# A change to a kernel

A Trainium2 kernel in Tile for eight cores. Each change is traced through the code before it is run; then its result is given, and at the end why.

## The inputs

From the reference program:

~~~python
D_MODEL = 1024
BATCH = 1
SEQ = 2048
DEPTH = 1
MIX_WIDTH = D_MODEL
ATT_WIDTH = MIX_WIDTH // 2
RWKV_WIDTH = MIX_WIDTH - ATT_WIDTH
HD_ATT = 64
H_ATT = ATT_WIDTH // HD_ATT
HD_RWKV = 64
H_RWKV = RWKV_WIDTH // HD_RWKV
Q_LORA = 256
KV_LATENT = 128
IDX_HEADS = 8
IDX_DIM = 64
TOPK_MAX = 256
Q_BLOCK = 128
NUM_BUCKETS = 32
MAX_DISTANCE = 128
DECAY_LORA = 64
AAA_LORA = 64
GATE_LORA = 160
GN_EPS = 64e-5
ATT_COLS = Q_LORA + KV_LATENT + IDX_DIM + IDX_HEADS
RWKV_COLS = 3 * RWKV_WIDTH + DECAY_LORA + AAA_LORA + GATE_LORA
IN_COLS = ATT_COLS + RWKV_COLS
D_FF = -(-8 * D_MODEL // 768) * 256
NORM_EPS = 1e-6
kernel_name = "hybrid_dsa_rwkv7_sandwich_adaln"
~~~

The reference program's inputs, by name, type and shape, before any split over the cores:

~~~text
x: bfloat16 [1, 2048, 1024]
c: bfloat16 [1, 1024]
rel_bias: bfloat16 [32, 8]
ada_w: bfloat16 [1, 1024, 6144]
ada_b: bfloat16 [1, 6144]
mix_pre_norm: bfloat16 [1, 1024]
mix_post_norm: bfloat16 [1, 1024]
ffn_pre_norm: bfloat16 [1, 1024]
ffn_post_norm: bfloat16 [1, 1024]
w_in: bfloat16 [1, 1024, 2280]
q_norm: bfloat16 [1, 256]
w_uq: bfloat16 [1, 256, 8, 64]
w_idx_q: bfloat16 [1, 256, 8, 64]
kv_norm: bfloat16 [1, 128]
idx_k_norm: bfloat16 [1, 64]
w_uk: bfloat16 [1, 8, 128, 64]
w_uv: bfloat16 [1, 8, 128, 64]
mu_shift: bfloat16 [1, 1824]
w0: bfloat16 [1, 512]
w_decay_up: bfloat16 [1, 64, 512]
a0: bfloat16 [1, 512]
w_aaa_up: bfloat16 [1, 64, 512]
w_gate_up: bfloat16 [1, 160, 512]
k_k: bfloat16 [1, 512]
k_a: bfloat16 [1, 512]
r_k: bfloat16 [1, 8, 64]
ln_x_gain: bfloat16 [1, 512]
ln_x_bias: bfloat16 [1, 512]
w_out: bfloat16 [1, 1024, 1024]
w_ffn_gate: bfloat16 [1, 1024, 2816]
w_ffn_up: bfloat16 [1, 1024, 2816]
w_ffn_down: bfloat16 [1, 2816, 1024]
~~~

## The kernel

This version passes the check below. Parts that the changes do not touch are left out, as marked.

~~~python
import contextlib
import ml_dtypes
import numpy as np
import concourse.bass as bass
import concourse.tile as tile
from concourse import mybir
from concourse.kernels.custom_comms.mesh import tile_mesh_allgather_device, tile_mesh_alltoall_device
F32 = mybir.dt.float32
BF = mybir.dt.bfloat16
FH = mybir.dt.float16
FR = mybir.dt.float32r
AF = mybir.ActivationFunctionType
OP = mybir.AluOpType
AX = mybir.AxisListType
GROUPS = [list(range(8))]
ALL8 = ("core_a", "core_b", "hbm")
NBIS = 13
DFF = 2816
NFT = DFF // 128
def input_shard_spec():
    return {"ada_w": (None, None, ALL8), "ada_b": (None, ALL8)}
def _t5_bucket(rel):
    nf = np.maximum(rel, 1).astype(np.float32)
    large = 16 + (np.log(nf / np.float32(16)) / np.float32(np.log(8.0)) * np.float32(16)).astype(np.int32)
    return np.where(rel < 16, rel, np.minimum(large, 31))
def _consts():
    p = np.arange(128)
    hh, ii = p // 16, p % 16
    cols = {}
    cols["ident"] = np.eye(128)
    dup = np.zeros((128, 128))
    dup[p % 64, p] = 1
    cols["dup"] = dup
    cols["blk1"] = blk = (p[:, None] // 64 == p[None] // 64).astype(np.float64)
    cols["mlow"] = blk * (p[:, None] > p[None])
    cols["mup"] = blk * (p[:, None] < p[None])
    cols["mupi"] = blk * (p[:, None] <= p[None])
    D = np.zeros((128, 8, 128))
    for j in range(8):
        D[p, j, 16 * j + ii] = 1
    cols["D"] = D.reshape(128, 1024)
    cols["R"] = D.transpose(2, 1, 0).reshape(128, 1024)
    E = np.zeros((128, 16))
    E[p, p % 16] = 1
    cols["E"] = E
    F = np.zeros((128, 8))
    F[p, p // 16] = 1
    cols["F"] = F
    hs = np.zeros((128, 2))
    hs[p, p // 64] = 1
    cols["hsel"] = hs
    sel = np.zeros((128, 2, 64))
    for par in range(2):
        sel[64 * par + np.arange(64), par, np.arange(64)] = 1
    cols["sel"] = sel.reshape(128, 128)
    cols["ones"] = np.ones((128, 128))
    off, n = {}, 0
    for k, v in cols.items():
        off[k] = (n, v.shape[1])
        n += v.shape[1]
    arr = np.concatenate(list(cols.values()), 1).astype(np.float32)
    return arr, off
class Arena:
    def __init__(self, pool, base, size):
        self.pool, self.cur, self.end, self.tags = pool, base, base + size, {}
    def __call__(self, shape, dt, name, tag=None, bufs=1, size=0):
        tag = tag or name
        if tag not in self.tags:
            n = mybir.dt.size(dt)
            for d in shape[1:]:
                n *= d
            n = max(size, (n + 31) // 32 * 32)
            self.tags[tag] = self.cur, bufs
            self.cur += n * bufs
            assert self.cur <= self.end, (name, self.cur, self.end)
        off, bufs = self.tags[tag]
        return self.pool.tile(shape, dt, name=name, tag=tag, bufs=bufs, offset=off)
def kernel(tc, ins, outs):
    with contextlib.ExitStack() as es:
        _kernel(tc, ins, outs, es)
def _kernel(tc, ins, outs, es):
    nc = tc.nc
    pid = nc.partition_id()
    V, S, G, PE = nc.vector, nc.scalar, nc.gpsimd, nc.tensor
    dma = nc.sync.dma_start
    def mm(out, lhsT, rhs, start, stop):
        PE.matmul(out, lhsT, rhs, start=start, stop=stop, skip_group_check=True)
    carr, coff = _consts()
    cdram = nc.inline_tensor(carr.astype(ml_dtypes.bfloat16), name="kconst_b")
    c32 = np.zeros((128, 54), np.float32)
    c32[:, :16] = np.arange(16)
    c32[:, 16:48] = 2.0 ** -np.arange(32)
    c32[:, 48:54] = [256.0, 1536.5, 1.0, -1.0, 0.0, 1.0]
    cdram32 = nc.inline_tensor(c32, name="kconst_f")
    rtab = np.zeros((8, 128, 2), np.float32)
    for r in range(8):
        rtab[r, :, 0] = r
        rtab[r, :, 1] = float(r > 0)
    rdram = nc.inline_tensor(rtab, name="kconst_r")
    v = np.arange(383)
    rel = 255 - v
    oh = np.zeros((32, 383), np.float32)
    oh[_t5_bucket(np.maximum(rel, 0)), v] = 1
    oh[31, :] -= 1
    ohdram = nc.inline_tensor(oh.astype(ml_dtypes.bfloat16), name="kconst_oh")
    big = es.enter_context(tc.sbuf_pool(name="big", bufs=1))
    pp = es.enter_context(tc.psum_pool(name="pp", bufs=1))
    KB = 1024
    cp = Arena(big, 0 * KB, 44 * KB)
    attw = Arena(big, 44 * KB, 28 * KB)
    qsE = Arena(big, 72 * KB, 12 * KB)
    qs = Arena(big, 84 * KB, 56 * KB)
    qsB = Arena(big, 178 * KB, 28 * KB)
    rkA = Arena(big, 72 * KB, 8 * KB)
    rkB = Arena(big, 80 * KB, 28 * KB)
    rkP = Arena(big, 80 * KB, 8 * KB)
    rkC = Arena(big, 92 * KB, 16 * KB)
    scA = Arena(big, 108 * KB, 32 * KB)
    early = Arena(big, 140 * KB, 38 * KB)
    ew = Arena(big, 178 * KB, 12 * KB)
    ixS = Arena(big, 116 * KB, 8 * KB)
    ixr = Arena(big, 124 * KB, 4 * KB)
    ck = Arena(big, 194 * KB, 12 * KB)
    cr = Arena(big, 140 * KB, 28 * KB)
    cs = Arena(big, 168 * KB, 30 * KB)
    wk2 = Arena(big, 128 * KB, 12 * KB)
    fwA = Arena(big, 140 * KB, 25 * KB)
    fwX = Arena(big, 108 * KB, 16 * KB)
    fwW = Arena(big, 165 * KB, 40 * KB)
    fwD = Arena(big, 72 * KB, 55 * KB)
    fwO = Arena(big, 165 * KB, 32 * KB)
    PSB = {"ps": (0, 4), "wide": (0, 2), "acc": (8192, 1), "tp": (10240, 1), "r": (12288, 2), "acc2": (12288, 1), "tp2": (14336, 1)}
    def ps(tag="ps", dt=F32):
        off, bufs = PSB[tag]
        n = (512 if dt == F32 else 1024) * (2 if tag == "wide" else 1)
        return pp.tile([128, n], dt, name="ps_" + tag, tag=tag, bufs=bufs, offset=off)
    pos = {}
    def load_rows(part, dst, names, q):
        n = 0
        for name in names:
            src = ins[name]
            if len(src.shape) == 3:
                src = src.rearrange("o h d -> o (h d)")
            ln = src.shape[1]
            full, rem = ln // 128, ln % 128
            if full:
                q.dma_start(out=dst[n:n + full, :], in_=src[:, 0:full * 128].rearrange("o (a p) -> (o a) p", p=128))
            if rem:
                q.dma_start(out=dst[n + full:n + full + 1, 0:rem], in_=src[:, full * 128:ln])
            pos[name] = (part, n)
            n += full + (1 if rem else 0)
        return n
    tabw = cp([1, 8], F32, "tabw")
    V.memset(tabw[:], 0.0)
    S.activation(tabw[:, 0:1], tabw[:, 1:2], AF.Exp)
    crow = cp([14, 128], BF, "crow")
    load_rows(0, crow, ["c", "ada_b"], nc.scalar)
    kb = cp([128, carr.shape[1]], BF, "kb")
    nc.scalar.dma_start(out=kb[:, 0:256], in_=cdram[:, 0:256])
    ada = qs([128, 8, 768], BF, "ada")
    adv = ins["ada_w"][0].rearrange("(k p) c -> p k c", p=128)
    for kt in range(0, 8, 2):
        dma(out=ada[:, kt:kt + 2, :], in_=adv[:, kt:kt + 2, :])
    vrow = [cp([128, 128], BF, f"vrow{i}") for i in range(2)]
    for i in range(2):
        G.memset(vrow[i][:], 0.0)
    load_rows(0, vrow[0], ["mix_pre_norm", "idx_k_norm", "kv_norm", "q_norm"], nc.sync)
    xc = qs([128, 2, 1024], BF, "xc")
    xi = cp([128, 2, 1024], BF, "xi")
    xcv = ins["x"].rearrange("o (r t p) d -> p (o r) t d", r=8, t=2)
    xiv = ins["x"].rearrange("o (t q r) d -> q t (o r) d", t=2, r=8)
    for t in range(2):
        dma(out=xc[:, t, :], in_=xcv[:, bass.ds(pid, 1), t, :].rearrange("q o d -> q (o d)"))
    watt = qs([128, 8, 464], BF, "watt")
    win = ins["w_in"][0].rearrange("(k p) c -> p k c", p=128)
    for kt in range(0, 8, 4):
        dma(out=watt[:, kt:kt + 4, 8:464], in_=win[:, kt:kt + 4, 0:456])
    for t in range(2):
        dma(out=xi[:, t, :], in_=xiv[:, t, bass.ds(pid, 1), :].rearrange("q o d -> q (o d)"))
    kf = cp([128, c32.shape[1]], F32, "kf")
    dma(out=kf[:], in_=cdram32[:, :])
    rt = cp([128, 2], F32, "rt")
    dma(out=rt[:], in_=rdram[bass.ds(pid, 1), :, :].rearrange("o p c -> p (o c)"))
    xp = cp([8, 128], BF, "xp")
    dma(out=xp[:], in_=ins["x"][0, bass.ds((pid * 256 + 2047) % 2048, 1), :].rearrange("o (a p) -> (o a) p", p=128))
    wuq = qsE([128, 2, 512], BF, "wuq")
    wuk = qsE([128, 8, 64], BF, "wuk")
    rb = qsE([32, 8], BF, "rb")
    ohw = qsE([32, 376], BF, "ohw")
    rbw = qsE([32, 16 * 129], BF, "rbw")
    V.memset(rbw[:], 0.0)
    ones32 = cp([128, 128], F32, "ones32")
    V.memset(ones32[:], 1.0)
    wiq = qs([128, 2, 512], BF, "wiq")
    wrk = early([128, 8, 1824], BF, "wrk")
    wdu = early([128, 512], BF, "wdu")
    wgu = early([128, 2, 512], BF, "wgu")
    wuv = attw([128, 8, 64], BF, "wuv")
    def K(name):
        a, n = coff[name]
        return kb[:, a:a + n]
    identb = K("ident")
    id32 = cp([128, 128], F32, "id32")
    V.tensor_copy(id32[:], identb)
    ident32 = id32[:]
    ident16 = cp([128, 128], FH, "ident16")
    V.tensor_copy(ident16[:], identb)
    smask = cp([128, 1024], BF, "smask")
    G.memset(smask[:], 1.0)
    G.memset(smask[:].rearrange("p (c t) -> p c t", t=64)[:, :, 0], 0.0)
    nhalf = cp([128, 16], F32, "nhalf")
    G.memset(nhalf[:], -0.5)
    def rsqrt(out, in_):
        n = 1
        for d in in_.shape[1:]:
            n *= d
        G.tensor_tensor(out, in_, nhalf[:in_.shape[0], :n], op=OP.pow)
    def C(name, i=0, n=1):
        part, o = pos[name]
        return cv[:, 128 * part + o + i:128 * part + o + i + n]
    def row_stat(src, npart, ncol, inv_n, eps, out, tag):
        junk = cp([128, 1024], BF, "junk", bufs=1)
        S.activation(junk[:npart, :ncol], src, AF.Square, accum_out=out)
        V.tensor_scalar(out, out, inv_n, eps, op0=OP.mult, op1=OP.add)
        rsqrt(out, out)
    def rst(tag="rs", bufs=4):
        return cp([128, 1], F32, tag, bufs=bufs)
    def norm_x(xt, tag):
        rs = rst(tag, 1)
        row_stat(xt, 128, 1024, 1.0 / 1024, 1e-6, rs[:], tag)
        xn = qsB([128, 1024], F32, "xn" + tag)
        V.tensor_scalar(xn[:], xt, rs[:], None, op0=OP.mult)
        return xn
    pst = ps("ps", BF)
    PE.transpose(pst[:, :14], crow[:], identb[0:14, 0:14])
    ccol = cp([128, 14], F32, "ccol")
    V.tensor_copy(ccol[:], pst[:, :14])
    th = cp([128, 8], F32, "th")
    S.activation(th[:], ccol[:, 0:8], AF.Tanh, scale=0.5)
    sc32 = cp([128, 8], F32, "sc32")
    V.scalar_tensor_tensor(sc32[:], th[:], 1.0, ccol[:, 0:8], op0=OP.add, op1=OP.mult)
    V.tensor_scalar(sc32[:], sc32[:], 0.5, None, op0=OP.mult)
    schl = cp([128, 8, 2], FH, "schl")
    V.tensor_copy(schl[:, :, 0], sc32[:])
    V.tensor_tensor(schl[:, :, 1], sc32[:], schl[:, :, 0], op=OP.subtract)
    psm = ps()
    for kt in range(8):
        for j in range(6):
            mm(psm[:, 2 * j:2 * j + 2], ada[:, kt, 128 * j:128 * j + 128], schl[:, kt, :], kt == 0 and j == 0, kt == 7)
    mod_my = cp([128, 6], F32, "mod_my")
    V.tensor_reduce(mod_my[:], psm[:, 0:12].rearrange("p (j t) -> p j t", t=2), axis=AX.X, op=OP.add)
    V.tensor_tensor(mod_my[:], mod_my[:], ccol[:, 8:14], op=OP.add)
    mod = cp([128, 8, 6], F32, "mod")
    tile_mesh_allgather_device(tc, mod[:], mod_my[:], "R p f -> S p R f", replica_groups=GROUPS)
    modv = mod[:].rearrange("p r j -> p (r j)")
    V.tensor_copy(wiq[0:1, 0, 0:8], mod[0:1, :, 0])
    V.tensor_copy(wuq[0:1, 0, 0:8], mod[0:1, :, 0])
    V.tensor_copy(wrk[0:1, 0:6, 0], mod[0:1, 0:6, 0])
    V.tensor_copy(kb[0:1, 256:264], mod[0:1, :, 0])
    load_rows(1, vrow[1], ["w0", "a0", "k_k", "k_a", "r_k", "ln_x_gain", "ln_x_bias", "mu_shift", "ffn_pre_norm", "mix_post_norm", "ffn_post_norm"], nc.sync)
    dma(out=wiq[:], in_=ins["w_idx_q"][0].rearrange("(k p) h d -> p k (h d)", p=128))
    dma(out=kb[:, 256:], in_=cdram[:, 256:])
    dma(out=wuq[:], in_=ins["w_uq"][0].rearrange("(k p) h d -> p k (h d)", p=128))
    dma(out=wuk[:], in_=ins["w_uk"][0].rearrange("h c d -> c h d"))
    dma(out=rb[:], in_=ins["rel_bias"][:, :])
    dma(out=ohw[:], in_=ohdram[:, bass.ds(7 - pid, 376)])
    for kt in range(6):
        dma(out=wrk[:, kt, :], in_=win[:, kt, 456:2280])
    cv = cp([128, 256], F32, "cv")
    cvb = cp([128, 16], BF, "cvb")
    def load_cv(part):
        pst2 = ps("tp", BF)
        PE.transpose(pst2[:, :128], vrow[part][:], identb)
        V.tensor_copy(cv[:, 128 * part:128 * part + 128], pst2[:, :128])
        if part == 0:
            V.tensor_copy(cvb[:], pst2[:, :16])
    load_cv(0)
    xns = {}
    for nm, xx in (("c", xc), ("i", xi)):
        for t in range(2):
            xns[nm, t] = norm_x(xx[:, t, :], nm + str(t))
    s_m = cp([128, 8], F32, "s_m")
    V.scalar_tensor_tensor(s_m[:], modv[:, 8:16], 1.0, C("mix_pre_norm", 0, 8), op0=OP.add, op1=OP.mult)
    hi_hi = qs([128, 8, 256], FH, "hi_hi")
    hi_lo = qsB([128, 8, 256], FH, "hi_lo")
    hc_hi = early([128, 8, 257], FH, "hc_hi")
    hc_lo = qsB([128, 8, 256], FH, "hc_lo")
    def norm_T(nm, hi, lo, coloff):
        for q in range(4):
            p = ps()
            for k in range(2):
                for t in range(2):
                    PE.transpose(p[:, 256 * k + 128 * t:256 * k + 128 * t + 128], xns[nm, t][:, 128 * (2 * q + k):128 * (2 * q + k) + 128], ident32)
            for k in range(2):
                kt = 2 * q + k
                h32 = qs([128, 256], F32, "h32", bufs=4)
                if kt % 4 != 3:
                    S.activation(h32[:], p[:, 256 * k:256 * k + 256], AF.Identity, bias=modv[:, kt:kt + 1], scale=s_m[:, kt:kt + 1])
                else:
                    V.tensor_scalar(h32[:], p[:, 256 * k:256 * k + 256], s_m[:, kt:kt + 1], modv[:, kt:kt + 1], op0=OP.mult, op1=OP.add)
                hs = hi[:, kt, coloff:coloff + 256]
                G.tensor_copy(hs, h32[:])
                V.tensor_tensor(lo[:, kt, :], h32[:], hs, op=OP.subtract)
    norm_T("c", hc_hi, hc_lo, 1)
    ikn = cp([128, 1], F32, "ikn")
    pik = ps("tp")
    mm(pik[:, 0:2], K("dup"), cvb[:, pos["idx_k_norm"][1]:pos["idx_k_norm"][1] + 2], True, True)
    V.tensor_copy(ikn[:], pik[:, 0:1])
    kv_my = qs([128, 768], FH, "kv_my")
    pkv = [ps("r"), ps("r")]
    for kt in range(8):
        for t in range(2):
            for lo in (0, 1):
                l = hc_lo[:, kt, 128 * t:128 * t + 128] if lo else hc_hi[:, kt, 1 + 128 * t:129 + 128 * t]
                mm(pkv[t][:, 0:192], l, watt[:, kt, 264:456], lo == 0 and kt == 0, lo == 1 and kt == 7)
    kss = cp([128, 4], F32, "kss")
    for t in range(2):
        junk = cp([128, 1024], BF, "junk", bufs=1)
        S.activation(junk[:, 0:64], pkv[t][:, 128:192], AF.Square, scale=0.125, accum_out=kss[:, 2 * t:2 * t + 1])
        S.activation(junk[:, 0:128], pkv[t][:, 0:128], AF.Square, scale=128.0 ** -0.5, accum_out=kss[:, 2 * t + 1:2 * t + 2])
    V.tensor_scalar(kss[:], kss[:], 1e-6, None, op0=OP.add)
    rsqrt(kss[:], kss[:])
    for t in range(2):
        p = pkv[t]
        ri, rk = kss[:, 2 * t:2 * t + 1], kss[:, 2 * t + 1:2 * t + 2]
        ikd = qs([128, 2, 64], F32, "ikd", bufs=2)
        V.tensor_scalar(ikd[:], p[:, 128:192].unsqueeze(1).to_broadcast([128, 2, 64]), ri, None, op0=OP.mult)
        V.tensor_scalar(kv_my[:, 256 + 128 * t:384 + 128 * t], p[:, 0:128], rk, None, op0=OP.mult)
        p2 = ps("acc")
        PE.transpose(p2[:, 0:128], ikd[:].rearrange("p a b -> p (a b)"), ident32)
        ik32 = qs([128, 128], F32, "ik32", bufs=2)
        S.activation(ik32[:], p2[:, 0:128], AF.Copy, scale=ikn[:])
        sl = kv_my[:, 512 + 128 * t:640 + 128 * t]
        V.tensor_copy(sl, ik32[:])
        V.tensor_tensor(sl[64:128], ik32[64:128, :], sl[64:128], op=OP.subtract)
        p3 = ps("tp", FH)
        PE.transpose(p3[:, 0:128], kv_my[:, 256 + 128 * t:384 + 128 * t], ident16[:])
        V.tensor_copy(kv_my[:, 128 * t:128 * t + 128], p3[:, 0:128])
    kvg = cp([128, 8, 768], FH, "kvg")
    tile_mesh_allgather_device(tc, kvg[:], kv_my[:], "R p f -> S p R f", replica_groups=GROUPS)
    for T in (wrk[0:1, 6:8, 0], wdu[0:1, 0:2], wgu[0:1, 0, 0:2], wuv[0:1, 0, 0:2]):
        G.tensor_copy(T, kvg[0:1, 7, 0:2])
    for kt in range(6, 8):
        dma(out=wrk[:, kt, :], in_=win[:, kt, 456:2280])
    dma(out=wdu[0:64, :], in_=ins["w_decay_up"][0])
    dma(out=wdu[64:128, :], in_=ins["w_aaa_up"][0])
    dma(out=wgu[:, 0, :], in_=ins["w_gate_up"][0, 0:128, :])
    dma(out=wgu[0:32, 1, :], in_=ins["w_gate_up"][0, 128:160, :])
    dma(out=wuv[:], in_=ins["w_uv"][0].rearrange("h c d -> c h d"))
    norm_T("i", hi_hi, hi_lo, 0)
    xpr = rst("xpr", 1)
    pxp = ps("r", BF)
    PE.transpose(pxp[:, 0:8], xp[:], identb[0:8, 0:8])
    xpT = cp([128, 8], F32, "xpT")
    V.tensor_copy(xpT[:], pxp[:, 0:8])
    xsq = cp([128, 8], F32, "xsq")
    V.tensor_tensor(xsq[:], xpT[:], xpT[:], op=OP.mult)
    pxs = ps("r")
    mm(pxs[:, 0:8], ones32[:], xsq[:], True, True)
    V.tensor_reduce(xpr[:], pxs[:, 0:8], axis=AX.X, op=OP.add)
    V.tensor_scalar(xpr[:], xpr[:], 1.0 / 1024, 1e-6, op0=OP.mult, op1=OP.add)
    rsqrt(xpr[:], xpr[:])
    V.tensor_scalar(xpT[:], xpT[:], xpr[:], None, op0=OP.mult)
    hp = cp([128, 8], F32, "hp")
    V.tensor_tensor(hp[:], xpT[:], s_m[:], op=OP.mult)
    V.tensor_tensor(hp[:], hp[:], modv[:, 0:8], op=OP.add)
    V.tensor_scalar(hc_hi[:, :, 0], hp[:], rt[:, 1:2], None, op0=OP.mult)
    V.tensor_copy(watt[:, :, 0:8], watt[:, :, 456:464])
    cq_hi = qsE([128, 2, 256], FH, "cq_hi")
    cq_lo = qs([128, 2, 256], FH, "cq_lo")
    iqT = attw([128, 2, 8, 128], FH, "iqT")
    iqlo = attw([64, 2, 8, 128], FH, "iqlo")
    qaT = attw([128, 2, 8, 128], FH, "qaT")
    kvg8 = cp([128, 1], F32, "kvg8")
    V.tensor_scalar(kvg8[:], C("kv_norm"), 0.125, None, op0=OP.mult)
    aiw = cp([128, 2, 8], F32, "aiw")
    sgs, cqns, ps0 = [], [], []
    for t in range(2):
        p = ps()
        ps0.append(p)
        for kt in range(8):
            for lo in (0, 1):
                l = (hi_lo if lo else hi_hi)[:, kt, 128 * t:128 * t + 128]
                mm(p[:, 0:264], l, watt[:, kt, 0:264], lo == 0 and kt == 0, lo == 1 and kt == 7)
    rqs = cp([128, 2], F32, "rqs")
    for t in range(2):
        junk = cp([128, 1024], BF, "junk", bufs=1)
        S.activation(junk[:, 0:256], ps0[t][:, 8:264], AF.Square, scale=1.0 / 16, accum_out=rqs[:, t:t + 1])
    V.tensor_scalar(rqs[:], rqs[:], 1e-6, None, op0=OP.add)
    rsqrt(rqs[:], rqs[:])
    for t in range(2):
        p = ps0[t]
        cqn = qs([128, 256], F32, "cqn", bufs=2)
        V.tensor_scalar(cqn[:], p[:, 8:264], rqs[:, t:t + 1], None, op0=OP.mult)
        cqns.append(cqn)
    for t in range(2):
        p5 = ps()
        for k in range(2):
            PE.transpose(p5[:, 128 * k:128 * k + 128], cqns[t][:, 128 * k:128 * k + 128], ident32)
        for k in range(2):
            cqT = qs([128, 128], F32, "cqT", bufs=4)
            V.tensor_scalar(cqT[:], p5[:, 128 * k:128 * k + 128], C("q_norm", k), None, op0=OP.mult)
            S.activation(cq_hi[:, k, 128 * t:128 * t + 128], p5[:, 128 * k:128 * k + 128], AF.Copy, scale=C("q_norm", k))
            V.tensor_tensor(cq_lo[:, k, 128 * t:128 * t + 128], cqT[:], cq_hi[:, k, 128 * t:128 * t + 128], op=OP.subtract)
        sg = cp([128, 8], F32, "sg", bufs=2)
        sgs.append(sg)
        V.tensor_scalar(sg[:], ps0[t][:, 0:8], 0.0, 2.0, op0=OP.is_ge, op1=OP.mult)
        V.tensor_scalar(sg[:], sg[:], -1.0, None, op0=OP.add)
        V.tensor_tensor(aiw[:, t, :], ps0[t][:, 0:8], sg[:], op=OP.mult)
    iq32s, iqhls, iqls = [], [], []
    for t in range(2):
        p6 = ps()
        for i, (a, k) in enumerate(((cq_hi, 0), (cq_hi, 1), (cq_lo, 0), (cq_lo, 1))):
            mm(p6[:], a[:, k, 128 * t:128 * t + 128], wiq[:, k, :], i == 0, i == 3)
        iq32 = qs([128, 8, 64], F32, "iq32", bufs=2)
        V.tensor_tensor(iq32[:], p6[:].rearrange("p (h d) -> p h d", h=8), aiw[:, t, :].unsqueeze(2).to_broadcast([128, 8, 64]), op=OP.mult)
        iqhl = qs([128, 8, 2, 64], FH, "iqhl", bufs=2)
        S.copy(iqhl[:], iq32[:].unsqueeze(2).to_broadcast([128, 8, 2, 64]))
        iql = qs([128, 8, 64], FH, "iql", bufs=2)
        V.tensor_tensor(iql[:], iq32[:], iqhl[:, :, 0, :], op=OP.subtract)
        iqhls.append(iqhl)
        iqls.append(iql)
    for t in range(2):
        p7 = ps("ps", FH)
        for h in range(8):
            PE.transpose(p7[:, 128 * h:128 * h + 128], iqhls[t][:, h].rearrange("p a b -> p (a b)"), ident16[:])
        S.copy(iqT[:, t].rearrange("p j (h i) -> p j h i", h=8), p7[:].rearrange("p (h j i) -> p j h i", h=8, j=8))
        p8 = ps("ps", FH)
        for h in range(8):
            PE.transpose(p8[0:64, 128 * h:128 * h + 128], iqls[t][:, h, :], ident16[:])
        V.tensor_copy(iqlo[:, t].rearrange("p j (h i) -> p j h i", h=8), p8[0:64].rearrange("p (h j i) -> p j h i", h=8, j=8))
    wukT = qsE([128, 4, 128], BF, "wukT")
    pw = ps("ps", BF)
    for a in range(4):
        PE.transpose(pw[:, 128 * a:128 * a + 128], wuk[:, 2 * a:2 * a + 2, :].rearrange("p h d -> p (h d)"), identb)
    S.copy(wukT[:].rearrange("p a c -> p (a c)"), pw[:, 0:512])
    for a in range(4):
        p = ps()
        for k in range(2):
            mm(p[:, 0:256], wuq[:, k, 128 * a:128 * a + 128], cq_hi[:, k, :], k == 0, k == 1)
        qT = qsE([128, 256], FH, "qT", bufs=2)
        S.copy(qT[:], p[:, 0:256])
        p2s = [ps(), ps()]
        for e in range(2):
            h = 2 * a + e
            mm(p2s[e][:, 0:256], wukT[64 * e:64 * e + 64, a, :], qT[64 * e:64 * e + 64, :], True, True)
            S.activation(qaT[:, :, :, 16 * h:16 * h + 16].rearrange("p t j i -> p (t j) i"), p2s[e][:, 0:256].rearrange("p (j i) -> p j i", i=16), AF.Copy, scale=kvg8[:])
    G.tensor_copy(rbw[:].rearrange("p (i x) -> p i x", x=129)[:, :, 0:128:16], rb[:].unsqueeze(1).to_broadcast([32, 16, 8]))
    pb = ps()
    for i in range(16):
        mm(pb[:, 0:256], rbw[:, 128 * i:128 * i + 128], ohw[:, 120 - 8 * i:376 - 8 * i], i == 0, i == 15)
    Bt = attw([128, 256], FH, "Bt")
    S.copy(Bt[:], pb[:, 0:256])
    def proj(i, m):
        p = ps("r")
        for kt in range(8):
            mm(p[:m, 0:257], wrk[:, kt, 128 * i:128 * i + m], hc_hi[:, kt, :], kt == 0, kt == 7)
        return p
    load_cv(1)
    omu = cp([128, 15], F32, "omu")
    V.tensor_scalar(omu[:], C("mu_shift", 0, 15), -1.0, 1.0, op0=OP.mult, op1=OP.add)
    def shifted(i, m, out):
        p = proj(i, m)
        s1 = ew([128, 257], F32, "s1", bufs=1)
        S.activation(s1[:m], p[:m, 0:257], AF.Copy, scale=C("mu_shift", i)[:m])
        V.scalar_tensor_tensor(out, p[:m, 1:257], omu[:m, i:i + 1], s1[:m, 0:256], op0=OP.mult, op1=OP.add)
    wa = early([128, 256], FH, "wa")
    shifted(12, 128, wa[:])
    S.activation(wa[0:64, :], wa[0:64, :], AF.Tanh)
    gd = early([128, 2, 256], FH, "gd")
    for i, m in ((0, 128), (1, 32)):
        shifted(13 + i, m, gd[:m, i, :])
        S.activation(gd[:m, i, :], gd[:m, i, :], AF.Tanh, scale=0.5)
        V.tensor_scalar(gd[:m, i, :], gd[:m, i, :], 0.5, 0.5, op0=OP.mult, op1=OP.add)
    A4 = [128, 4, 256]
    Rt = rkA(A4, BF, "Rt")
    Vt = ew(A4, BF, "Vt")
    gT = rkA(A4, BF, "gT")
    bv = rkA(A4, BF, "bv")
    tokV = rkA([128, 2, 4, 128], BF, "tokV")
    At, Kt, Btl, Kh, Bh = [ck(A4, BF, nm) for nm in ("At", "Kt", "Btl", "Kh", "Bh")]
    GC = cp([128, 4, 4], F32, "GC")
    hw0 = cp([128, 8], F32, "hw0")
    V.tensor_scalar(hw0[:, 0:4], C("w0", 0, 4), 0.5, None, op0=OP.mult)
    V.tensor_scalar(hw0[:, 4:8], C("a0", 0, 4), 0.5, None, op0=OP.mult)
    ka = cp([128, 8], F32, "ka")
    V.tensor_scalar(ka[:, 0:4], C("k_a", 0, 4), 0.5, None, op0=OP.mult)
    V.tensor_scalar(ka[:, 4:8], C("k_a", 0, 4), -0.5, 1.0, op0=OP.mult, op1=OP.add)
    CD = -0.5 * float(np.exp(-0.5))
    k_ = ew(A4, FH, "k_")
    kk = ew(A4, FH, "kk")
    kk2 = ew(A4, BF, "kk2", tag="kk2")
    tha = ew(A4, FH, "tha")
    ld = rkB(A4, F32, "ld")
    L = rkB(A4, F32, "L")
    lp = rkB(A4, F32, "lp")
    Gf = rkB(A4, BF, "Gf")
    Gi = rkB(A4, BF, "Gi")
    Gp = rkB(A4, BF, "Gp")
    r_ = rkB(A4, FH, "r_")
    t1 = rkB(A4, FH, "t1")
    k2 = rkB(A4, FH, "k2")
    bb = rkB(A4, FH, "bb")
    rkk = rkB(A4, BF, "rkk")
    pnt = ps("r")
    for a in range(4):
        shifted(4 + a, 128, k_[:, a, :])
        V.tensor_scalar(kk[:, a, :], k_[:, a, :], C("k_k", a), None, op0=OP.mult)
        S.activation(kk2[:, a, :], kk[:, a, :], AF.Square)
        for t in range(2):
            mm(pnt[:, 8 * t + 2 * a:8 * t + 2 * a + 2], kk2[:, a, 128 * t:128 * t + 128], K("hsel"), True, True)
    ninv = cp([128, 16], F32, "ninv")
    V.tensor_scalar(ninv[:], pnt[:, 0:16], 1e-24, None, op0=OP.max)
    rsqrt(ninv[:], ninv[:])
    nex = ew([128, 16, 64], FH, "nex", tag="kk2")
    G.tensor_scalar(ninv[:], ninv[:], -1.0, None, op0=OP.mult)
    G.tensor_copy(nex[:], ninv[:].unsqueeze(2).to_broadcast([128, 16, 64]))
    for a in range(4):
        pz = ps("r")
        mm(pz[:, 0:256], wdu[0:64, 128 * a:128 * a + 128], wa[0:64, :], True, True)
        S.activation(ld[:, a, :], pz[:, 0:256], AF.Tanh, scale=0.5, bias=hw0[:, a:a + 1])
        pa = ps("r")
        mm(pa[:, 0:256], wdu[64:128, 128 * a:128 * a + 128], wa[64:128, :], True, True)
        S.activation(tha[:, a, :], pa[:, 0:256], AF.Tanh, scale=0.5, bias=hw0[:, 4 + a:5 + a])
        V.tensor_scalar(t1[:, a, :], tha[:, a, :], ka[:, a:a + 1], ka[:, 4 + a:5 + a], op0=OP.mult, op1=OP.add)
    f2 = lambda T: T[:].rearrange("p a t -> p (a t)")
    V.tensor_scalar(f2(ld), f2(ld), CD, CD, op0=OP.mult, op1=OP.add)
    V.tensor_tensor_scan(f2(L), smask[:], f2(ld), 0.0, op0=OP.mult, op1=OP.add)
    S.activation(f2(Gf), f2(L), AF.Exp)
    S.activation(f2(Gi), f2(L), AF.Exp, scale=-1.0)
    G.tensor_tensor(f2(lp), f2(L), f2(ld), op=OP.subtract)
    S.activation(f2(Gp), f2(lp), AF.Exp)
    S.activation(GC[:], L[:].rearrange("p a (c t) -> p a c t", t=64)[:, :, :, 63], AF.Exp)
    V.tensor_tensor(f2(k2), f2(k_), f2(t1), op=OP.mult)
    V.tensor_scalar(f2(tha), f2(tha), -0.5, -0.5, op0=OP.mult, op1=OP.add)
    for a in range(4):
        shifted(a, 128, r_[:, a, :])
    for a in range(4):
        shifted(8 + a, 128, Vt[:, a, :])
    for half in range(2):
        pkn = ps("r")
        for a in (2 * half, 2 * half + 1):
# ... lines 543 to 547 left out
    V.tensor_tensor(f2(bb), f2(kk), f2(tha), op=OP.mult)
    V.tensor_tensor(f2(At), f2(kk), f2(Gp), op=OP.mult)
    V.tensor_tensor(f2(Btl), f2(bb), f2(Gi), op=OP.mult)
    V.tensor_tensor(f2(Kt), f2(k2), f2(Gi), op=OP.mult)
    V.tensor_tensor(f2(Rt), f2(r_), f2(Gf), op=OP.mult)
    c4 = lambda T: T[:].rearrange("p a (c t) -> p (a c) t", t=64)
    gcb = GC[:].rearrange("p a c -> p (a c)").unsqueeze(2).to_broadcast([128, 16, 64])
    G.tensor_tensor(c4(Bh), c4(Btl), gcb, op=OP.mult)
    G.tensor_tensor(c4(Kh), c4(Kt), gcb, op=OP.mult)
    for a in range(4):
        V.tensor_scalar(rkk[:, a, :], r_[:, a, :], C("r_k", a), None, op0=OP.mult)
    G.tensor_tensor(f2(rkk), f2(rkk), f2(k2), op=OP.mult)
# ... lines 560 to 577 left out
    PQ = rkP([64, 4, 8, 128], BF, "PQ")
    DG = cr([128, 2, 8, 64], BF, "DG")
# ... lines 580 to 589 left out
    def v4(p):
        return p[:].rearrange("p (a n) -> p a n", a=4)
    P4 = [128, 4, 128]
    grp = {}
    def chunk_group(cpi, par):
        sl = lambda T, a: T[64 * par:64 * par + 64, a, 128 * cpi:128 * cpi + 128]
        tk = lambda nm, a: tok[nm][:, cpi, a, 64 * par:64 * par + 64]
        def four(f):
            p = ps("r")
            for a in range(4):
                f(p[:, 128 * a:128 * a + 128], a)
            return p
        def masked(lh, rh, mask, dst):
            p = four(lambda o, a: mm(o, sl(lh, a), sl(rh, a), True, True))
            V.tensor_tensor(dst[:], v4(p), K(mask).unsqueeze(1).to_broadcast(P4), op=OP.mult)
            return dst
        gi = 2 * cpi + par
        NT = masked(Btl, At, "mup", cr(P4, BF, "NT0", bufs=2))
        N = cr(P4, BF, "N0", bufs=2)
# ... lines 609 to 613 left out
        X = cr(P4, BF, "X", bufs=4)
# ... lines 615 to 620 left out
        for k in range(6):
# ... lines 622 to 627 left out
            X = Xn
            if k < 5:
# ... lines 630 to 632 left out
                if k < 4:
# ... lines 634 to 636 left out
                    N = Nn
                NT = NTn
# ... lines 639 to 655 left out
        FT = rkC([64, 4, 128], BF, f"FT{gi}")
# ... lines 657 to 684 left out
    V.tensor_scalar(itmp[:], itmp[:], 1024.0, -1e-30, op0=OP.add, op1=OP.mult)
    V.tensor_scalar(itm2[:], itm2[:], rt[:, 0:1], -1e30, op0=OP.is_gt, op1=OP.mult)
    V.tensor_tensor(pen[:, 1, :], itmp[:], itm2[:], op=OP.add)
    def keyaps(base, k0, n):
        r = []
        k = k0
        while k < k0 + n:
            if k % 256 == 0 and k0 + n - k >= 256:
                m = (k0 + n - k) // 256
                r.append((k - k0, 256 * m, kvg[:, k // 256:k // 256 + m, base:base + 256]))
                k += 256 * m
            else:
                r.append((k - k0, 128, kvg[:, k // 256, base + k % 256:base + k % 256 + 128]))
                k += 128
        return r
# ... lines 700 to 702 left out
    def idx_scores(t):
# ... lines 704 to 722 left out
        B = Bs[:, t:t + 1]
# ... lines 724 to 728 left out
    def bisect(t):
        ZE, ZS = 1e-26, 2.0 ** -88
# ... lines 731 to 735 left out
        B = Bs[:, t:t + 1]
        stp = cp([128, 32], F32, f"stp{t}")
        def junk():
            return scA([128, 2048], BF, "cjunk1", tag="cjunk") if t else bj0([128, 1024], BF, "cjunk0")
        def count():
            jk = junk()
            if t:
                jka = scA([128, 2048], BF, "cjunk2", tag="sc2")
                S.activation(jka[:, :na], score[t][:, nd:], AF.Sign, bias=tt_[:], scale=-1.0, accum_out=sgn[:])
            V.tensor_scalar(jk[:, :nd], score[t][:, :nd], tt_[:], 0.0, op0=OP.is_ge, op1=OP.add, accum_out=cnt[:])
            if t:
                V.scalar_tensor_tensor(cnt[:], cnt[:], 2.0, sgn[:], op0=OP.mult, op1=OP.subtract)
# ... lines 748 to 761 left out
        V.tensor_tensor(tt_[:], w[:], sc[:], op=OP.mult)
        V.tensor_scalar(stp[:], kf[:, 16:48], sc[:], None, op0=OP.mult)
        for it in range(2, NBIS):
            count()
# ... lines 766 to 776 left out
        oh8 = cp([128, 8], F32, f"oh8_{t}")
        V.scalar_tensor_tensor(oh8[:], kf[:, 0:8], cnt[:], v8[:], op0=OP.is_equal, op1=OP.mult)
        V.tensor_reduce(kth[:], oh8[:], axis=AX.X, op=OP.add)
        if t == 0:
# ... lines 781 to 785 left out
    XB = cs([64, 8, 128], BF, "XB", bufs=2)
    G.memset(XB[:, :, 64:128], 0.0)
    G.tensor_copy(XB[:, :, 0:64], ident32[0:64, 0:64].unsqueeze(1).to_broadcast([64, 8, 64]))
    for c in range(4):
# ... lines 790 to 797 left out
        XB = XBn
# ... lines 799 to 815 left out
    Sc = rkB([64, 4, 512], BF, "Sc", tag="lp")
    V.tensor_copy(Sc[:, 0, :], Sall[:, bass.ds(pid, 1), :].rearrange("p o n -> p (o n)"))
    for c in range(3):
        p = ps("r")
# ... lines 820 to 824 left out
    for cpi in range(2):
# ... lines 826 to 843 left out
        V.tensor_scalar(va[:], va[:], 1.0 / 64, 64e-5, op0=OP.mult, op1=OP.add)
        rsqrt(va[:], va[:])
        yn = cs([128, 8, 64], FH, "yn", tag="XB")
        V.tensor_tensor(yn[:], yc[:], va[:].unsqueeze(2).to_broadcast([128, 8, 64]), op=OP.mult)
# ... lines 848 to 861 left out
    def attention(t, j):
# ... lines 863 to 868 left out
        ops = ps("acc" + sfx)
        for un in range(nu):
# ... lines 871 to 893 left out
            for b in range(nk // 128):
                kb_ = k0 // 128 + b
                mm(ops[:, 128 * un:128 * un + 128], pT[:, 128 * b:128 * b + 128], kvg[:, kb_ // 2, 256 + 128 * (kb_ % 2):384 + 128 * (kb_ % 2)], un == 0 and b == 0, b == nk // 128 - 1)
        osb = cp([128, 128], FH, "osb", bufs=2)
        wn = cp([128, 2], F32, "wn", bufs=3)
# ... lines 899 to 915 left out
    def out_heads(t):
        for a in range(4):
            p = ps()
            for e in range(2):
                mm(p[64 * e:64 * e + 64, 0:128], wuv[:, 2 * a + e, :], oT[:, 2 * a + e, 128 * t:128 * t + 128], True, True)
            S.copy(yT[:, a, 128 * t:128 * t + 128], p[:, 0:128])
# ... lines 922 to 930 left out
    def bcast_rows(col, nm):
        o = fwA([128, 1024], BF, nm)
        for q in range(2):
            p = ps("r")
            for k in range(4):
                dg = cp([128, 128], FH, "dg", bufs=2)
                V.tensor_scalar(dg[:], identb, col[:, 4 * q + k:4 * q + k + 1], None, op0=OP.mult)
                mm(p[:, 128 * k:128 * k + 128], K("ones"), dg[:], True, True)
            S.copy(o[:, 512 * q:512 * q + 512], p[:])
        return o
# ... lines 941 to 943 left out
    hfT = fwA([128, 8, 256], FH, "hfT")
    wo = ins["w_out"][0].rearrange("(k p) c -> p k c", p=128)
    wots = []
    for k in range(0, 8, 2):
        wot = fwX([128, 2, 1024], BF, "wot", bufs=4)
        dma(out=wot[:], in_=wo[:, k:k + 2, :])
        wots.append(wot)
    def post(pq, resid, gv, out):
# ... lines 952 to 957 left out
        r = rst("rsp", 2)
        rsqrt(r[:], ss[:, 0:1])
        for q in range(2):
            tmp = fwA([128, 512], F32, "tmp", bufs=2)
            V.scalar_tensor_tensor(tmp[:], pq[q][:], r[:], gv[:, 512 * q:512 * q + 512], op0=OP.mult, op1=OP.mult)
            V.tensor_tensor(out[:, 512 * q:512 * q + 512], tmp[:], resid[:, 512 * q:512 * q + 512], op=OP.add)
    def mix_out(t):
        pmx = [ps("ps"), ps("ps")]
        for k in range(8):
            l = yT[:, k, 128 * t:128 * t + 128] if k < 4 else yrc[:, k - 4, 128 * t:128 * t + 128]
            for q in range(2):
                mm(pmx[q][:], l, wots[k // 2][:, k % 2, 512 * q:512 * q + 512], k == 0, k == 7)
        post(pmx, xi[:, t, :], gmv, x1[:, t, :])
        rs = rst("rsx", 2)
        row_stat(x1[:, t, :], 128, 1024, 1.0 / 1024, 1e-6, rs[:], "rsx")
# ... lines 973 to 987 left out
    mix_out(0)
    wgv = ins["w_ffn_gate"][0].rearrange("(k p) c -> p k c", p=128)
    wuv_ = ins["w_ffn_up"][0].rearrange("(k p) c -> p k c", p=128)
    wdv = ins["w_ffn_down"][0].rearrange("(k p) c -> p k c", p=128)
    actT = fwD([128, NFT, 256], FH, "actT")
    wts = []
    for f in range(0, NFT, 2):
        wg2 = fwW([128, 8, 256], BF, "wg2", tag="ws", bufs=10)
        dma(out=wg2[:], in_=wgv[:, :, 128 * f:128 * f + 256])
        wu2 = fwW([128, 8, 256], BF, "wu2", tag="ws", bufs=10)
        dma(out=wu2[:], in_=wuv_[:, :, 128 * f:128 * f + 256])
        wd2 = fwD([128, 2, 1024], BF, "wd2", tag="wd2", bufs=11)
        G.dma_start(out=wd2[:], in_=wdv[:, f:f + 2, :])
        wts.append((wg2, wu2, wd2))
    def gate_up(f, c0, nc_):
        wg2, wu2, wd2 = wts[f // 2]
        e = f % 2
        p = ps()
        for kt in range(8):
            mm(p[:, 0:nc_], wg2[:, kt, 128 * e:128 * e + 128], hfT[:, kt, c0:c0 + nc_], kt == 0, kt == 7)
        for kt in range(8):
            mm(p[:, 256:256 + nc_], wu2[:, kt, 128 * e:128 * e + 128], hfT[:, kt, c0:c0 + nc_], False, kt == 7)
        sl_ = fwA([128, 256], F32, "sl_", bufs=3)
        S.activation(sl_[:, :nc_], p[:, 0:nc_], AF.Tanh, scale=0.5)
        V.scalar_tensor_tensor(sl_[:, :nc_], sl_[:, :nc_], 1.0, p[:, 0:nc_], op0=OP.add, op1=OP.mult)
        V.scalar_tensor_tensor(actT[:, f, c0:c0 + nc_], sl_[:, :nc_], 0.5, p[:, 256:256 + nc_], op0=OP.mult, op1=OP.mult)
    def down(f, t, pf):
        for q in range(2):
            mm(pf[q][:], actT[:, f, 128 * t:128 * t + 128], wts[f // 2][2][:, f % 2, 512 * q:512 * q + 512], f == 0, f == NFT - 1)
# ... lines 1017 to 1035 left out
    for t, pf in ((0, pf0), (1, pf1)):
# ... lines 1037 to 1044 left out
        for q in range(2):
            dma(out=ov[:, t, :, 512 * q:512 * q + 512], in_=og[q][:])
~~~

## The check

Each version is built for the chip and then run in the instruction-level simulator with its race detector on. The run must end, and the outputs must be finite and agree with the reference within bounds. A version can fail by a data race, a semaphore race, a deadlock, NaN or inf, wrong values, a read of memory that it has not written, or a refusal by the build. The simulator fills memory that was never written with NaN and refuses most reads of bytes that still belong to an earlier tile. Tile gives a tile its slot at its first write; tiles of one tag take their slots in the order in which the code first writes them, while other ready work may be reordered; a deadlock over slots is found when the kernel is built. The race detector takes semaphore waits and drains, with what follows from them, as order. Queue order serves between TensorE's matmuls and transposes, except in the row-tile case below; on another engine it does not order a compute instruction's write after an earlier compute instruction's read, whatever the distance. It also counts as data races, when nothing orders them, two engines on one PSUM bank and 32-partition quadrant, reads included; two matmuls from different row tiles of one tiling mode into one bank and quadrant; and two Pool instructions in which different Q7 cores both read or both write the same 16 partitions, the cores being counted from each operand's start partition. A wait on an engine's compute instruction covers its earlier compute instructions. Most reads of SBUF or PSUM bytes last written under another tensor's name are refused, padding included.

## Change 1, to the kernel above

~~~diff
--- before.py
+++ after.py
@@ -214,7 +214,7 @@
         n = 1
         for d in in_.shape[1:]:
             n *= d
-        G.tensor_tensor(out, in_, nhalf[:in_.shape[0], :n], op=OP.pow)
+        G.tensor_scalar(out, in_, 0.0, -0.5, op0=OP.add, op1=OP.pow)
     def C(name, i=0, n=1):
         part, o = pos[name]
         return cv[:, 128 * part + o + i:128 * part + o + i + n]
~~~

### Trace

1. The diff has one hunk, inside `rsqrt(out, in_)`. The two-input Pool op `G.tensor_tensor(out, in_, nhalf[:in_.shape[0], :n], op=OP.pow)` becomes the one-input Pool op `G.tensor_scalar(out, in_, 0.0, -0.5, op0=OP.add, op1=OP.pow)`. Engine, `out` and `in_` stay. The read of `nhalf`, a [128,16] F32 tile in `cp`, goes, and `n` is still computed but no longer used. No PSUM bank, DMA, pool tag or offset changes.

2. Values. The old form gives in_ ** nhalf with every element of `nhalf` set by `G.memset(nhalf[:], -0.5)`, so in_ ** -0.5. The new form gives (in_ + 0.0) ** -0.5. Is the operand order the same? In `tensor_scalar`, op1 takes the op0 result as its left input: the code's own `V.tensor_scalar(out, out, inv_n, eps, op0=OP.mult, op1=OP.add)` shows that chain. Subtraction and division would expose a reversal; for pow the base is the streamed value, as in the usual add-then-pow form. With a base of 4.0 both forms give 0.5. A reversed order, (-0.5) ** x, would need an explicit reverse flag, and none is written.

3. Domain, call by call:
 - `row_stat`: sum of squares times 1/1024 plus 1e-6, positive.
 - `kss` [128,4]: all four columns are written by the accumulator outputs at 2t and 2t+1 for t = 0 and 1, then 1e-6 is added.
 - `xpr` [128,1]: a reduced sum over 1024, plus 1e-6.
 - `rqs` [128,2]: both columns written, plus 1e-6.
 - `ninv` [128,16]: `V.tensor_scalar(ninv[:], pnt[:, 0:16], 1e-24, None, op0=OP.max)`. The smallest base, 1e-24, gives 1e12, finite in fp32, and 1e-24 + 0.0 is unchanged.
 - `va`: eps 64e-5 is added just before.
 - `post`: `ss[:, 0:1]` is written in lines left out, but its value is the same before and after.
 No base becomes zero or negative because of the edit, so neither NaN nor inf arises from it.

4. Shapes. The old form needed `nhalf` to match `in_`, at most 16 wide. Immediates have no shape, so [128,1], [128,2], [128,4], [128,16] and `va` (broadcast later to [128,8,64], hence 8 wide) all fit. `in_` and `out` have equal shapes at each printed call.

5. Legality on the engine. Can Pool take `tensor_scalar` with immediates? The passing code has `G.tensor_scalar(ninv[:], ninv[:], -1.0, None, op0=OP.mult)`, so the instruction exists there with an immediate. Pool already evaluates `OP.pow` in the removed line. What remains is the pair (add, pow) in a two-op form; the Trainium skill does not say which ALU ops Pool's `tensor_scalar` accepts. Both halves are ordinary ALU ops on fp32, and nothing printed excludes their combination. This is the residual risk. Pool must not touch PSUM: the operands are `out`, `kss`, `xpr`, `rqs`, `ninv`, `va`, `r` and `ss`; those with printed allocations are `cp` SBUF tiles, and the removed op already ran on Pool with the same operands.

6. Ordering. Does in-place use, as in `rsqrt(kss[:], kss[:])`, create a hazard? Each element is read and then written by the same op, as before. The producer is Vector and the wait follows from the tracked read of `in_`, which is still an operand. Consumers read `out`, still tracked.

7. Pool neighbours. After `rsqrt(ninv[:], ninv[:])` comes the multiply by -1.0 and then `G.tensor_copy(nex[:], ...)`. The skill's GPSIMD page says that consecutive Pool instructions are no barrier between Q7 cores, and that core k serves partitions 16k to 16k+15. All three start at partition 0 over 128 partitions, so each core meets its own rows, and the dependence through `ninv` is tracked by name. The removed wait covered only the `nhalf` memset, whose result the new op does not read. Could that wait have ordered something else? Any other access has its own tracked dependence, generated from its operands.

8. Unused tile. `nhalf` is still allocated and memset, with no printed reader left. A written and unread tile keeps its bytes and offset in `cp`; the arena total does not move, and its tag has one tile, so no slot wait can close a cycle.

9. Precision and port use. One fp32 add of zero is exact, so results match apart from how pow itself is evaluated. With one SBUF input instead of two, Pool's read of the shared port shrinks; that touches timing only.

10. Weighing. The partly omitted `post` uses the same helper with unchanged operands. The riskiest new point is the (add, pow) immediate pair on Pool, supported by the existing `G.tensor_scalar` and by the pow that Pool already ran; tracked `in_` and `out` close the ordering. The forecast is a pass, with a build refusal as the main alternative.

Verdict before the run: it passes the check (chance of passing: 87 in 100).

### Result

The version was refused by the build.

~~~text
AssertionError: tensor_scalar on nc.gpsimd: op0=add and op1=pow must each be one of bypass, add, subtract, mult, max, min, is_equal, is_gt, is_ge, is_le, is_lt, the Pool engine's TENSOR_SCALAR op set (neuron-cc: NCC_IXCG966 "Instruction engine check failed (Pool)"; a bit-vector op pair is a Vector-engine-only form there, NCC_IBIR766). not_equal and the bit-vector ops run on nc.vector.tensor_scalar; divide, pow, mod and abs_max on neither engine's tensor_scalar
~~~

## Why change 1 failed

Another version passed the same check. Against the failing version (the hunks that bear on the fault; 5 others are left out):

~~~diff
--- before.py
+++ after.py
@@ -214,7 +209,7 @@
         n = 1
         for d in in_.shape[1:]:
             n *= d
-        G.tensor_scalar(out, in_, 0.0, -0.5, op0=OP.add, op1=OP.pow)
+        G.tensor_tensor(out, in_, nhalf[:in_.shape[0], :n], op=OP.pow)
     def C(name, i=0, n=1):
         part, o = pos[name]
         return cv[:, 128 * part + o + i:128 * part + o + i + n]
~~~

The changed line `G.tensor_scalar(out, in_, 0.0, -0.5, op0=OP.add, op1=OP.pow)` asks the Pool engine for a `tensor_scalar` whose second op is `pow`. The message lists the ops that form accepts on Pool: bypass, add, subtract, mult, max, min and five compares. `add` is in the list and `pow` is not, so the assertion fires. It also says that `pow` is accepted on neither engine's `tensor_scalar`. The rule comes from the message; the printed code does not state it.

The message speaks only of the engine, the instruction and its two ops, so operand values, shapes and ordering play no part. The message does not name the call. In code order the first use of the helper is in `row_stat`, reached through `norm_x`, so that call is the likely one.

In the repair, the hunk shown restores `G.tensor_tensor(out, in_, nhalf[:in_.shape[0], :n], op=OP.pow)`. There the exponent is a tensor, filled by `G.memset(nhalf[:], -0.5)`, and the instruction is the two-tensor form, which the build accepts in the passing kernel. This cures the fault, since the refused instruction no longer exists.

On a chip. The build refuses this version, so no program exists and nothing reaches a chip.

The trace in hindsight. Step 5 went wrong. It said "Both halves are ordinary ALU ops on fp32, and nothing printed excludes their combination", and took legality from two different instructions: `pow` from the removed `tensor_tensor`, and `tensor_scalar` from `G.tensor_scalar(ninv[:], ninv[:], -1.0, None, op0=OP.mult)`. That `tensor_scalar` accepts `pow` was never checked.

The printed code held a hint, though no proof. The kernel fills a [128,16] tile with a constant only to give `pow` a tensor exponent, while its printed `tensor_scalar` calls, on either engine, use add, mult, max or compares and never `pow`. Knowledge of the op set of Pool's `tensor_scalar` would have settled it.

Step 2 leaned on "the usual add-then-pow form", which by the message neither engine's `tensor_scalar` accepts. Step 10 repeated the inference of step 5 as support. Step 7 said the dropped wait "covered only the `nhalf` memset", which no printed line establishes. Step 3's arithmetic, 1e-24 to the power -0.5 giving 1e12, is right but could not decide the case.

To carry over. When a change moves an ALU op from `tensor_tensor` to `tensor_scalar`, check that op against the set the new instruction accepts on that engine. Its use in another instruction form on the same engine is no evidence, as `pow` on Pool shows here.
